# Start-up of the first layer: how many weight units are loaded in chunks with the input, which queue carries the input chunks, and the matmul order of the first four feature units

A Trainium2 kernel in Tile, reviewed for correctness before it was run.

## The reference

~~~python
import jax, jax.numpy as jnp
from jax import lax
import numpy as np
D_MODEL = 1024
BATCH = 1
SEQ = 512
DEPTH = 2
RET_HEADS = 4
RET_QK_DIM = 128
RET_V_DIM = 256
MLSTM_HEADS = 4
MLSTM_QK_DIM = 128
MLSTM_V_DIM = 256
CONV_WIDTH = 4
CHUNK = 128
D_FF = -(-8 * D_MODEL // (3 * 256)) * 256
ROPE_BASE = 10000.0
NORM_EPS = 1e-5
DEEPNORM_ALPHA = (2 * DEPTH) ** 0.25
DEEPNORM_BETA = (8 * DEPTH) ** -0.25
RET_QK = RET_HEADS * RET_QK_DIM
RET_V = RET_HEADS * RET_V_DIM
ML_QK = MLSTM_HEADS * MLSTM_QK_DIM
ML_V = MLSTM_HEADS * MLSTM_V_DIM
IN_SIZES = (RET_QK, RET_QK, RET_V, RET_V, 2 * ML_QK, ML_V, ML_V, MLSTM_HEADS, MLSTM_HEADS, D_MODEL, D_MODEL)
IN_BETA = (1.0, 1.0, DEEPNORM_BETA, 1.0, 1.0, DEEPNORM_BETA, 1.0, 1.0, 1.0, 1.0, 1.0)
IN_OFFSETS = tuple(int(o) for o in np.cumsum(IN_SIZES)[:-1])
D_IN = int(sum(IN_SIZES))
kernel_name = "retnet_mlstm_gated_hybrid_deepnorm"
def _layer_norm(x, g, b):
    xf = x.astype(jnp.float32)
    mu = xf.mean(-1, keepdims=True)
    var = jnp.square(xf - mu).mean(-1, keepdims=True)
    return ((xf - mu) * lax.rsqrt(var + NORM_EPS) * g.astype(jnp.float32) + b.astype(jnp.float32)).astype(x.dtype)
def _head_norm(h, g):
    B, S, H, d = h.shape
    mu = h.mean(-1, keepdims=True)
    var = jnp.square(h - mu).mean(-1, keepdims=True)
    hn = ((h - mu) * lax.rsqrt(var + NORM_EPS)).reshape(B, S, H * d)
    return hn * g.astype(jnp.float32)
def _rotary(x, pos):
    half = x.shape[-1] // 2
    inv_freq = ROPE_BASE ** (-jnp.arange(half, dtype=jnp.float32) / half)
    ang = pos.astype(jnp.float32)[:, None] * inv_freq[None, :]
    cos = jnp.cos(ang)[None, :, None, :]
    sin = jnp.sin(ang)[None, :, None, :]
    x1, x2 = x[..., :half], x[..., half:]
    return jnp.concatenate([x1 * cos - x2 * sin, x1 * sin + x2 * cos], axis=-1)
def _causal_depthwise_conv(x, w, b):
    C = x.shape[-1]
    y = lax.conv_general_dilated(
        x, w[:, None, :].astype(x.dtype), window_strides=(1,), padding=[(CONV_WIDTH - 1, 0)],
        dimension_numbers=('NWC', 'WIO', 'NWC'), feature_group_count=C)
    return y + b.astype(x.dtype)
def _retention(q, k, v):
    B, S, H, dk = q.shape
    dv = v.shape[-1]
    L = CHUNK
    N = S // L
    log_gamma = jnp.log(1.0 - jnp.power(2.0, -5.0 - jnp.arange(H, dtype=jnp.float32)))
    q = q.reshape(B, N, L, H, dk)
    k = k.reshape(B, N, L, H, dk)
    v = v.reshape(B, N, L, H, dv)
    idx = jnp.arange(L, dtype=jnp.float32)
    rel = idx[:, None] - idx[None, :]
    causal = rel >= 0
    decay = jnp.where(causal[None], jnp.exp(log_gamma[:, None, None] * jnp.where(causal, rel, 0.0)[None]), 0.0)
    scores = jnp.einsum('bnihd,bnjhd->bnhij', q, k) * decay[None, None]
    o_intra = jnp.einsum('bnhij,bnjhe->bnihe', scores, v)
    k_dec = k * jnp.exp(log_gamma[None, :] * (L - 1 - idx)[:, None])[None, None, :, :, None]
    kv = jnp.einsum('bnjhd,bnjhe->nbhde', k_dec, v)
    chunk_decay = jnp.exp(log_gamma * L)[None, :, None, None]
    def step(R, kv_n):
        return R * chunk_decay + kv_n, R
    _, R_prev = lax.scan(step, jnp.zeros((B, H, dk, dv), jnp.float32), kv)
    q_dec = q * jnp.exp(log_gamma[None, :] * (idx + 1.0)[:, None])[None, None, :, :, None]
    o_inter = jnp.einsum('bnihd,nbhde->bnihe', q_dec, R_prev)
    return (o_intra + o_inter).reshape(B, S, H, dv)
def _mlstm(q, k, v, i_pre, f_pre):
    B, S, H, dk = q.shape
    dv = v.shape[-1]
    L = CHUNK
    N = S // L
    k = k * (dk ** -0.5)
    q = q.reshape(B, N, L, H, dk)
    k = k.reshape(B, N, L, H, dk)
    v = v.reshape(B, N, L, H, dv)
    log_f = jax.nn.log_sigmoid(f_pre).reshape(B, N, L, H).transpose(0, 1, 3, 2)
    log_i = i_pre.reshape(B, N, L, H).transpose(0, 1, 3, 2)
    b = jnp.cumsum(log_f, axis=-1)
    b_end = b[..., -1]
    causal = jnp.tril(jnp.ones((L, L), dtype=bool))
    log_D = jnp.where(causal, b[..., :, None] - b[..., None, :] + log_i[..., None, :], -jnp.inf)
    log_w_end = b_end[..., None] - b + log_i
    m_loc = log_w_end.max(-1)
    w_end = jnp.exp(log_w_end - m_loc[..., None])
    kv = jnp.einsum('bnhs,bnshd,bnshe->nbhde', w_end, k, v)
    ksum = jnp.einsum('bnhs,bnshd->nbhd', w_end, k)
    def step(carry, inp):
        C, n, m = carry
        kv_n, ks_n, mloc_n, bend_n = inp
        m_new = jnp.maximum(bend_n + m, mloc_n)
        a = jnp.exp(bend_n + m - m_new)
        c = jnp.exp(mloc_n - m_new)
        C_new = a[..., None, None] * C + c[..., None, None] * kv_n
        n_new = a[..., None] * n + c[..., None] * ks_n
        return (C_new, n_new, m_new), (C, n, m)
    init = (jnp.zeros((B, H, dk, dv), jnp.float32), jnp.zeros((B, H, dk), jnp.float32), jnp.zeros((B, H), jnp.float32))
    _, (C_prev, n_prev, m_prev) = lax.scan(
        step, init, (kv, ksum, m_loc.transpose(1, 0, 2), b_end.transpose(1, 0, 2)))
    log_inter = b + m_prev.transpose(1, 0, 2)[..., None]
    m_row = jnp.maximum(log_D.max(-1), log_inter)
    D = jnp.exp(log_D - m_row[..., None])
    inter = jnp.exp(log_inter - m_row)
    qk = jnp.einsum('bnthd,bnshd->bnhts', q, k) * D
    num = (jnp.einsum('bnhts,bnshe->bnthe', qk, v)
           + jnp.einsum('bnthd,nbhde->bnthe', q, C_prev) * inter.transpose(0, 1, 3, 2)[..., None])
    den = qk.sum(-1) + jnp.einsum('bnthd,nbhd->bnht', q, n_prev) * inter
    denom = jnp.maximum(jnp.abs(den), jnp.exp(-m_row)).transpose(0, 1, 3, 2)[..., None]
    return (num / denom).reshape(B, S, H, dv)
def setup_inputs(seed: int = 0) -> dict:
    key = jax.random.key(seed)
    ks = jax.random.split(key, 20)
    f32 = jnp.float32
    def nrm(k, shape, scale):
        return jax.random.normal(k, shape, f32) * scale
    x = nrm(ks[0], (BATCH, SEQ, D_MODEL), 1.0)
    col_scale = jnp.concatenate([jnp.full((n,), c, f32) for n, c in zip(IN_SIZES, IN_BETA)])
    w_in = nrm(ks[1], (DEPTH, D_MODEL, D_IN), D_MODEL ** -0.5) * col_scale
    b_if = jnp.concatenate([
        nrm(ks[2], (DEPTH, MLSTM_HEADS), 0.1),
        jnp.linspace(3.0, 6.0, MLSTM_HEADS, dtype=f32)[None, :] + nrm(ks[3], (DEPTH, MLSTM_HEADS), 0.1)], axis=-1)
    b_merge = nrm(ks[4], (DEPTH, 2 * D_MODEL), 0.02)
    conv_w = nrm(ks[5], (DEPTH, CONV_WIDTH, 2 * ML_QK), CONV_WIDTH ** -0.5)
    conv_b = nrm(ks[6], (DEPTH, 2 * ML_QK), 0.02)
    ret_norm_g = 1.0 + nrm(ks[7], (DEPTH, RET_V), 0.02)
    mlstm_norm_g = 1.0 + nrm(ks[8], (DEPTH, ML_V), 0.02)
    w_proj_ret = nrm(ks[9], (DEPTH, RET_V, D_MODEL), RET_V ** -0.5 * DEEPNORM_BETA)
    w_proj_mlstm = nrm(ks[10], (DEPTH, ML_V, D_MODEL), ML_V ** -0.5 * DEEPNORM_BETA)
    w_out = nrm(ks[11], (DEPTH, D_MODEL, D_MODEL), D_MODEL ** -0.5 * DEEPNORM_BETA)
    ln1_g = 1.0 + nrm(ks[12], (DEPTH, D_MODEL), 0.02)
    ln1_b = nrm(ks[13], (DEPTH, D_MODEL), 0.02)
    w_gate_up = nrm(ks[14], (DEPTH, D_MODEL, 2 * D_FF), D_MODEL ** -0.5)
    w_down = nrm(ks[15], (DEPTH, D_FF, D_MODEL), D_FF ** -0.5 * DEEPNORM_BETA)
    ln2_g = 1.0 + nrm(ks[16], (DEPTH, D_MODEL), 0.02)
    ln2_b = nrm(ks[17], (DEPTH, D_MODEL), 0.02)
    return {"x": x, "w_in": w_in, "b_if": b_if, "b_merge": b_merge, "conv_w": conv_w, "conv_b": conv_b,
            "ret_norm_g": ret_norm_g, "mlstm_norm_g": mlstm_norm_g, "w_proj_ret": w_proj_ret,
            "w_proj_mlstm": w_proj_mlstm, "w_out": w_out, "ln1_g": ln1_g, "ln1_b": ln1_b,
            "w_gate_up": w_gate_up, "w_down": w_down, "ln2_g": ln2_g, "ln2_b": ln2_b}
def reference(x, w_in, b_if, b_merge, conv_w, conv_b, ret_norm_g, mlstm_norm_g, w_proj_ret,
              w_proj_mlstm, w_out, ln1_g, ln1_b, w_gate_up, w_down, ln2_g, ln2_b):
    B, S, _ = x.shape
    dt = x.dtype
    f32 = jnp.float32
    pos = jnp.arange(S, dtype=jnp.int32)
    for l in range(DEPTH):
        proj = x @ w_in[l]
        (r_q, r_k, r_v, r_g, m_qk, m_v, m_o, m_i, m_f, g_a, g_b) = jnp.split(proj, IN_OFFSETS, axis=-1)
        rq = _rotary(r_q.astype(f32).reshape(B, S, RET_HEADS, RET_QK_DIM), pos)
        rk = _rotary(r_k.astype(f32).reshape(B, S, RET_HEADS, RET_QK_DIM), pos) * (RET_QK_DIM ** -0.5)
        rv = r_v.astype(f32).reshape(B, S, RET_HEADS, RET_V_DIM)
        o_ret = _head_norm(_retention(rq, rk, rv), ret_norm_g[l]) * jax.nn.silu(r_g.astype(f32))
        y_ret = o_ret.astype(dt) @ w_proj_ret[l]
        qk_c = jax.nn.silu(_causal_depthwise_conv(m_qk, conv_w[l], conv_b[l])).astype(f32)
        mq = qk_c[..., :ML_QK].reshape(B, S, MLSTM_HEADS, MLSTM_QK_DIM)
        mk = qk_c[..., ML_QK:].reshape(B, S, MLSTM_HEADS, MLSTM_QK_DIM)
        mv = m_v.astype(f32).reshape(B, S, MLSTM_HEADS, MLSTM_V_DIM)
        i_pre = m_i.astype(f32) + b_if[l, :MLSTM_HEADS].astype(f32)
        f_pre = m_f.astype(f32) + b_if[l, MLSTM_HEADS:].astype(f32)
        o_ml = _head_norm(_mlstm(mq, mk, mv, i_pre, f_pre), mlstm_norm_g[l]) * jax.nn.sigmoid(m_o.astype(f32))
        y_ml = o_ml.astype(dt) @ w_proj_mlstm[l]
        gate_a = jax.nn.sigmoid(g_a + b_merge[l, :D_MODEL])
        gate_b = jax.nn.sigmoid(g_b + b_merge[l, D_MODEL:])
        mix = (gate_a * y_ret + gate_b * y_ml) @ w_out[l]
        x = _layer_norm(DEEPNORM_ALPHA * x + mix, ln1_g[l], ln1_b[l])
        gu = x @ w_gate_up[l]
        hidden = jax.nn.silu(gu[..., :D_FF]) * gu[..., D_FF:]
        x = _layer_norm(DEEPNORM_ALPHA * x + hidden @ w_down[l], ln2_g[l], ln2_b[l])
    return x
_drawn_inputs = setup_inputs
def setup_inputs(seed=0):
    import zlib
    import numpy as np
    out = dict(_drawn_inputs(seed))
    spreads = {}
    factors = {'b_merge': 8.0, 'conv_b': 8.0, 'ret_norm_g': 34.419, 'mlstm_norm_g': 35.781}
    for name, (base, spread) in spreads.items():
        noise = np.random.default_rng([zlib.crc32(name.encode()), seed]).standard_normal(out[name].shape)
        drawn = base * np.exp(spread * noise) if base else spread * noise
        out[name] = __import__('jax').numpy.asarray(drawn.astype(out[name].dtype))
    for name, factor in factors.items():
        out[name] = (out[name] * factor).astype(out[name].dtype)
    return out
~~~

## The kernel before

This version passed the check below.

Parts that the change does not touch are left out, as marked.

~~~python
import math
from collections import deque
from contextlib import ExitStack
import concourse.bass as bass
import concourse.tile as tile
from concourse import mybir
from concourse.masks import make_identity
from concourse._compat import with_exitstack
F32 = mybir.dt.float32
F32R = mybir.dt.float32r
AF = mybir.ActivationFunctionType
ALU = mybir.AluOpType
P = 128
S = 512
DM = 1024
NB = S // P
L = 2
NH = 4
DK = 128
DV = 256
KT = DM // P
DFF = 2816
FT = DFF // P
EPS = 1e-5
ALPHA = (2 * L) ** 0.25
KSCALE = DK ** -0.5
O_RQ, O_RK, O_RV, O_RG, O_MQK, O_MV, O_MO, O_I, O_F, O_GA, O_GB = (
    0, 512, 1024, 2048, 3072, 4096, 5120, 6144, 6148, 6152, 7176)
C_BM, C_CW, C_CB, C_RG, C_MG, C_BIF, C_KW, C_N = 0, 16, 48, 56, 64, 72, 73, 81
NRING = 5
NRAW = 5
NFIRST = 3
LOOK = 4
NWARM = 8
UNIT = 1024
DOWN0 = [(2 * i, 2 * i + 1) for i in range(FT // 2)]
DOWN1 = DOWN0
QUAD_BLOCKS = ((0, 0), (1, 1), (0, 1), (1, 0))
QUAD_OPS = ("B11", "B22", "T1", "T3", "T2", "B21", "T4")
def layer_plan():
    plan = []
    def feat(w, col):
        plan.append(("F", w, col))
    def tok(w, col, kts):
        for kk in kts:
            plan.append(("T", w, kk, col))
    k8 = [(2 * i, 2 * i + 1) for i in range(KT // 2)]
    for p in range(2):
        for h in (2 * p, 2 * p + 1):
            feat("in", O_RQ + h * P)
            feat("in", O_RK + h * P)
        if p == 0:
            feat("if", 0)
        tok("in", O_RV + p * 512, k8)
        tok("in", O_RG + p * 512, k8)
    for p in range(2):
        for h in (2 * p, 2 * p + 1):
            feat("in", O_MQK + h * P)
            feat("in", O_MQK + 512 + h * P)
        tok("in", O_MV + p * 512, k8)
        tok("in", O_MO + p * 512, k8)
    for w, col in (("in", O_GA), ("in", O_GB), ("ret", 0), ("ml", 0)):
        for m in range(8):
            feat(w, col + m * P)
    for c in range(2):
        tok("out", c * 512, k8)
    for j in range(2):
        feat("gu", j * P)
        feat("gu", DFF + j * P)
    for j in range(2, FT, 2):
        for c in (0, DFF):
            feat("gu", c + j * P)
            feat("gu", c + (j + 1) * P)
    tok("down", 0, DOWN0)
    tok("down", 512, DOWN1)
    return plan
NUNIT = len(layer_plan())
QUADS = [layer_plan().index(("F", w, c + j * P)) for w, c, js in (("in", O_MQK, (0, 2)), ("in", O_GA, (0, 4)),
                                                                  ("in", O_GB, (0, 4)), ("gu", 0, range(2, FT, 2))) for j in js]
UNIT_IF = layer_plan().index(("F", "if", 0))
@with_exitstack
def decoder_trunk(ctx: ExitStack, tc: tile.TileContext, wall, xT_in, x_in, pvec, lnp, rtab, out):
    nc = tc.nc
    ctx.enter_context(tc.manual_schedule(engines={mybir.EngineType.PE, mybir.EngineType.SP}))
    cst = ctx.enter_context(tc.tile_pool(name="cst", bufs=1))
    big = ctx.enter_context(tc.tile_pool(name="big", bufs=1))
    wp = ctx.enter_context(tc.tile_pool(name="wp", bufs=NRING))
    reg = ctx.enter_context(tc.tile_pool(name="reg", bufs=1))
    sm = ctx.enter_context(tc.tile_pool(name="sm", bufs=2))
    dr = ctx.enter_context(tc.tile_pool(name="dr", bufs=1, space=bass.MemoryType.DRAM))
    psm = ctx.enter_context(tc.tile_pool(name="psm", bufs=4, space=bass.MemoryType.PSUM))
    psa = ctx.enter_context(tc.tile_pool(name="psa", bufs=4, space=bass.MemoryType.PSUM))
    def main_bank():
        return psm.tile([P, 512], F32, tag="m", name="pm")
    def aux_bank():
        return psa.tile([P, 512], F32, tag="a", name="pa")
    def scratch(shape, name):
        return reg.tile(shape, F32, tag="sc", name=name, bufs=4)
    def bigpair(which, name):
        h = big.tile([P, KT, S], F32R, tag=f"{which}h", name=f"{name}h")
        l = big.tile([P, KT, S], F32R, tag=f"{which}l", name=f"{name}l")
# ... lines 102 to 105 left out
    for l in range(L):
        i = 0
        while i < NUNIT:
            n, m = len(loads), l * NUNIT + i
            if i in QUADS:
                loads += [(m, kc) for kc in QUAD_BLOCKS]
                operands += [(o, n) for o in QUAD_OPS]
                i += 4
            else:
                loads.append((m, None))
                operands.append(("I" if i == UNIT_IF else "P", n))
                i += 1
    total = len(operands)
# ... lines 119 to 125 left out
    def issue_dma(n):
        while state["dma"] < min(n, len(loads)):
            i = state["dma"]
            m, kc = loads[i]
            r = wp.tile([P, UNIT], F32, tag="raw", name="wraw", bufs=NRAW)
            if kc is None:
                nc.sync.dma_start(r, wall[m])
            else:
                nc.sync.dma_start(pairs(r), block(m, kc))
            raw_t[i] = r
            state["dma"] += 1
# ... lines 137 to 153 left out
    def hi_to(n):
        while state["hi"] < min(n, total, state["used"] + NRING):
            i = state["hi"]
            sum_to(i + 1)
            hi = wp.tile([P, UNIT], F32R, tag="hi", name="whi")
# ... lines 159 to 161 left out
    def prep_to(n):
        while state["prep"] < min(n, total, state["used"] + NRING):
# ... lines 164 to 166 left out
            hi, r = prep_t[i][0], sum_t.pop(i)
            lo = None
            if kind == "I":
                half = lambda t: t.rearrange("p (k m) -> p k m", k=KT)[:, :, P // 2 :]
                lo_of(half(hi), half(r), half(hi))
            else:
                lo = wp.tile([P, UNIT], F32R, tag="lo", name="wlo")
                lo_of(lo, r, hi)
            prep_t[i].append(lo)
            state["prep"] += 1
            if kind == "T3":
# ... lines 178 to 195 left out
    SLOW = 5
# ... lines 197 to 208 left out
    def drain():
        while side:
            slot()
    def feat_mms(pm, w, xh, xl, c0, c1, slots=True):
        hi = w[0].rearrange("p (k m) -> p k m", k=KT)
        lo = w[1].rearrange("p (k m) -> p k m", k=KT)
        for k in range(KT):
            nc.tensor.matmul(pm[:, c0:c1], lhsT=hi[:, k], rhs=xh[:, k, c0:c1], start=(k == 0), stop=False)
            nc.tensor.matmul(pm[:, c0:c1], lhsT=hi[:, k], rhs=xl[:, k, c0:c1], start=False, stop=False)
            nc.tensor.matmul(pm[:, c0:c1], lhsT=lo[:, k], rhs=xh[:, k, c0:c1], start=False, stop=(k == KT - 1))
            if slots and k % 2 == 1:
                slot()
    def feat(xh, xl, evac):
        w = take()
        pm = main_bank()
        feat_mms(pm, w, xh, xl, 0, S)
        used()
        evac(pm)
    def feat_if(xh, xl, evac):
        w = take()
        pm = main_bank()
        hi = w[0].rearrange("p (k m) -> p k m", k=KT)
        for k in range(KT):
            nc.tensor.matmul(pm, lhsT=hi[:, k], rhs=xh[:, k], start=(k == 0), stop=False)
            nc.tensor.matmul(pm, lhsT=hi[:, k], rhs=xl[:, k], start=False, stop=(k == KT - 1))
            if k % 4 == 3:
                slot()
        used()
        evac(pm)
    def feat_split(xh, xl, evacs, between):
        ws = [take() for _ in evacs]
        pms = [main_bank() for _ in evacs]
        for n, (pm, w) in enumerate(zip(pms, ws)):
            feat_mms(pm, w, xh, xl, 0, S // 2, False)
            between(n)
        for pm, w, ev in zip(pms, ws, evacs):
            feat_mms(pm, w, xh, xl, S // 2, S)
            used()
            ev(pm)
    def quad(xh, xl, sh, sl, ev):
        t1, t2 = slice(0, S // 2), slice(S // 2, S)
        banks = {n: main_bank() if n != "b" else aux_bank() for n in "aecdb"}
        x1, x2 = slice(0, 4), slice(4, 8)
        for name, act, bank, first in (("p1", (x1, t1), "a", True), ("p3", 3, "e", True), ("p5", 0, "c", True),
                                       ("p7", 2, "d", True), ("p6", 1, "b", True), ("p2", (x2, t1), "a", False),
                                       ("p4", (x2, t2), "d", False)):
            w = take()
            hi, lo = (t.rearrange("p (j k m) -> p j k m", j=2, k=4) for t in w)
            if isinstance(act, int):
                ah, al = sh[:, act], sl[:, act]
            else:
                ah, al = xh[:, act[0], act[1]], xl[:, act[0], act[1]]
            for j in range(2):
                pm = banks[bank][:, j * 256 : (j + 1) * 256]
                for k in range(4):
                    go = first and j == 0 and k == 0
                    for n, (x, y) in enumerate(((hi, ah), (hi, al), (lo, ah))):
                        nc.tensor.matmul(pm, lhsT=x[:, j, k], rhs=y[:, k], start=go and n == 0,
                                         stop=j == 1 and k == 3 and n == 2, skip_group_check=not first)
                slot()
            state["used"] += 1
            n = state["used"]
            prep_to(n + 4)
            late = ev(name, banks)
            hi_to(n + 5)
            sum_to(n + 6)
            if late:
                late()
    def first_units(evacs):
        ws = [take() for _ in evacs[:NFIRST]]
        pms = [main_bank() for _ in ws]
        for k in range(KT):
            for pm, w in zip(pms, ws):
                hi = w[0].rearrange("p (k m) -> p k m", k=KT)
                lo = w[1].rearrange("p (k m) -> p k m", k=KT)
                nc.tensor.matmul(pm, lhsT=hi[:, k], rhs=xh[:, k], start=(k == 0), stop=False)
                nc.tensor.matmul(pm, lhsT=lo[:, k], rhs=xh[:, k], start=False, stop=False)
                nc.tensor.matmul(pm, lhsT=hi[:, k], rhs=xl[:, k], start=False, stop=(k == KT - 1))
        for pm, ev in zip(pms, evacs):
            used()
            ev(pm)
        for ev in evacs[NFIRST:]:
            feat(xh, xl, ev)
    def tok_mm(pm, w, j, sh, sl, k, b, first, last):
        hi = w[0].rearrange("p (k m) -> p k m", k=2)
        lo = w[1].rearrange("p (k m) -> p k m", k=2)
        a = slice(b * P, (b + 1) * P)
        nc.tensor.matmul(pm, lhsT=sh(k)[:, a], rhs=hi[:, j], start=first, stop=False)
        nc.tensor.matmul(pm, lhsT=sl(k)[:, a], rhs=hi[:, j], start=False, stop=False)
        nc.tensor.matmul(pm, lhsT=sh(k)[:, a], rhs=lo[:, j], start=False, stop=last)
    def tok_units(pms, sh, sl, kts, first, last, evac=None, ahead=None):
        for n, kk in enumerate(kts):
            if ahead:
                ahead(kk[0])
            w = take()
            for b in range(NB):
                for j, k in enumerate(kk):
                    tok_mm(pms[b], w, j, sh, sl, k, b, first and n == 0 and j == 0,
                           last and n == len(kts) - 1 and j == 1)
                if last and n == len(kts) - 1 and evac:
                    evac(b, pms[b])
                if b == NB - 1:
                    used()
                slot()
    def tok_blocks(pms, sh, sl, kts, first, evac, within):
        ws = [take() for _ in kts]
        for b in range(NB):
            for n, kk in enumerate(kts):
                for j, k in enumerate(kk):
                    tok_mm(pms[b], ws[n], j, sh, sl, k, b, first and n == 0 and j == 0,
                           n == len(kts) - 1 and j == 1)
                if b == NB - 1:
                    used()
                if n == 0:
                    within(b)
            evac(b, pms[b])
    ordered = {mybir.EngineType.Activation, mybir.EngineType.DVE, mybir.EngineType.Pool}
    K8 = [(2 * i, 2 * i + 1) for i in range(KT // 2)]
    ident = cst.tile([P, P], F32, name="ident")
    make_identity(nc, ident)
    zero = cst.tile([P, P], F32, name="zero")
    nc.vector.memset(zero, 0.0)
    warm = main_bank()
    for _ in range(NWARM):
        nc.tensor.matmul(warm[:, :P], lhsT=zero, rhs=zero, start=True, stop=True)
    nhalf = cst.tile([P, NB], F32, name="nhalf")
    nc.vector.memset(nhalf, -0.5)
    pvs = []
    for l in range(L):
        pv = cst.tile([P, C_N], F32, name=f"pv{l}")
        nc.gpsimd.dma_start(pv, pvec[l])
        pvs.append(pv)
    xh, xl = bigpair("A", "x0")
    cur = "A"
    firsts = []
    for i in range(NFIRST):
        firsts.append([wp.tile([P, UNIT], F32, tag="raw", name="wraw", bufs=NRAW),
                       wp.tile([P, UNIT], F32R, tag="hi", name="whi"), wp.tile([P, UNIT], F32R, tag="lo", name="wlo")])
    k0 = 0
    for n in (1, 1, 2, 2, 2):
        t = scratch([P, n, S], "xraw")
        ks, cs = slice(k0, k0 + n), slice(k0 * P, (k0 + n) * P)
        nc.sync.dma_start(t, xT_in[:, ks, :])
        for i, (r, hi, lo) in enumerate(firsts):
            nc.sync.dma_start(r[:, cs], wall[i][:, cs])
        if k0 == 0:
            nc.vector.tensor_copy(xh[:, ks, :], t)
        else:
            nc.scalar.copy(xh[:, ks, :], t)
        lo_of(xl[:, ks, :], t, xh[:, ks, :])
        for r, hi, lo in firsts:
            nc.scalar.copy(hi[:, cs], r[:, cs])
            lo_of(lo[:, cs], r[:, cs], hi[:, cs])
        k0 += n
    for i, (r, hi, lo) in enumerate(firsts):
        prep_t[i] = (hi, lo)
    state["dma"] = state["sum"] = state["hi"] = state["prep"] = NFIRST
    tab = reg.tile([P, 6, S], F32, tag="tab", name="rtab")
    nc.sync.dma_start(tab[:, 0:2], rtab[:, 0:2])
    issue_dma(NFIRST + 1)
    nc.sync.dma_start(tab[:, 2:6], rtab[:, 2:6])
    issue_dma(NFIRST + NRAW - 1)
    x_tok = x_in
    def rstd_of(var, n):
        ve = sm.tile([P, NB], F32, tag="ve", name="ve")
        rs = sm.tile([P, NB], F32, tag="rs", name="rs")
        nc.vector.tensor_scalar(out=ve[:, :n], in0=var, scalar1=EPS, scalar2=None, op0=ALU.add)
        nc.gpsimd.tensor_tensor(out=rs[:, :n], in0=ve[:, :n], in1=nhalf[:, :n], op=ALU.pow)
        return rs
    HC = S // 2
    W1 = HC + P
    O_KS, O_QD, O_ST = 4 * W1, 4 * W1 + 4 * P, 4 * W1 + 4 * P + 2 * HC
    NPP = O_ST + 2 * (DV + 2)
    def scores(qk, hh, box, mult, key_weight, query_weight):
        pp = reg.tile([P, NPP], F32R, tag="pp", name="pp")
        box[0] = pp
        q, k = qk[:, 2 * hh], qk[:, 2 * hh + 1]
        for c in range(2):
            pa = aux_bank()
            t0, t1, t2 = c * HC, c * HC + P, (c + 1) * HC
            nc.tensor.matmul(pa[:, :HC], lhsT=k[:, t0:t1], rhs=q[:, t0:t2], start=True, stop=True)
            nc.tensor.matmul(pa[:, HC:W1], lhsT=k[:, t1:t2], rhs=q[:, t1:t2], start=True, stop=True)
            pf = scratch([P, W1], "pf")
            mult(pf, pa, c)
            hi, lo = pp[:, 2 * c * W1 : (2 * c + 1) * W1], pp[:, (2 * c + 1) * W1 : (2 * c + 2) * W1]
            nc.scalar.copy(hi, pf)
            lo_of(lo, pf, hi)
            yield
        pa = aux_bank()
        for j in range(2):
            nc.tensor.transpose(pa[:, j * P : (j + 1) * P], k[:, j * P : (j + 1) * P], ident)
        kw = key_weight()
        for j in range(2):
            src, o = pa[:, j * P : (j + 1) * P], O_KS + 2 * j * P
            nc.scalar.activation(pp[:, o : o + P], src, AF.Copy, scale=kw[j])
            nc.vector.scalar_tensor_tensor(out=pp[:, o + P : o + 2 * P], in0=src, scalar=kw[j],
                                           in1=pp[:, o : o + P].bitcast(F32), op0=ALU.mult, op1=ALU.subtract)
        qf = scratch([P, HC], "qf")
        query_weight(qf, q[:, HC:])
        hi, lo = pp[:, O_QD : O_QD + HC], pp[:, O_QD + HC : O_QD + 2 * HC]
        nc.scalar.copy(hi, qf)
        lo_of(lo, qf, hi)
        yield
    def three(pa, a, b, first, last):
        nc.tensor.matmul(pa, lhsT=a[0], rhs=b[0], start=first, stop=False)
        nc.tensor.matmul(pa, lhsT=a[0], rhs=b[1], start=False, stop=False)
        nc.tensor.matmul(pa, lhsT=a[1], rhs=b[0], start=False, stop=last)
    def weighted(box, vh, vl, hh, nv, done):
        pp = box[0]
# ... lines 418 to 426 left out
        for i in range(NB):
            c, e = i // 2, i % 2
            pa = aux_bank()
            w = [(0, e * P)] + ([(1, HC)] if e else [])
            for n, (j, o) in enumerate(w):
                three(pa[:, :nv], cut(2 * c * W1 + o, P, W1), val(2 * c + j), n == 0, c == 0 and n == e)
            if c:
                three(pa[:, :nv], cut(O_QD + e * P, P, HC), st, False, True)
            done(i, pa)
            yield
    def head_norms(oo, p, gt, gain, od):
        rss, mvs = [], []
        for hh in range(2):
            mv = sm.tile([P, NB, 2], F32, tag="mv", name="mv")
            for b in range(NB):
                st = sm.tile([P, 6], F32, tag="st", name="st")
# ... lines 443 to 459 left out
        for hh in range(2):
            m = 2 * (2 * p + hh)
            t = scratch([P, 2, S], "ot")
            for f in range(2):
                pa = aux_bank()
                for b in range(NB):
                    nc.tensor.transpose(pa[:, b * P : (b + 1) * P], oo[:, hh, b, f * P : (f + 1) * P], ident)
                nc.scalar.activation(t[:, f], pa, AF.Copy, scale=gain[:, m + f : m + f + 1])
                yield
            nc.gpsimd.dma_start(od[:, m : m + 2], t)
            yield
    def fetch(od, his, los):
        for i in range(4):
# ... lines 473 to 476 left out
            yield
            hi, lo = (x[i // 2][:, 2 * i % 4 : 2 * i % 4 + 2] for x in (his, los))
            nc.scalar.copy(hi, t)
            yield
            yield
            lo_of(lo, t, hi)
            yield
    class Halves:
        def __init__(self, ts):
            self.ts = ts
        def __getitem__(self, a):
            return self.ts[a[1] // 4][:, a[1] % 4, a[2]] if len(a) == 3 else self.ts[a[1] // 4][:, a[1] % 4]
    def sum_views(which, name):
        return tuple(t.rearrange("p (s m) (c t) -> p s (m c) t", s=4, c=2) for t in bigpair(which, name))
    def input_sums(xh, xl, sh, sl):
        t1, t2 = slice(0, S // 2), slice(S // 2, S)
        for m in range(4):
            t = scratch([P, 2, S], "xs")
            for i in range(2):
                nc.gpsimd.tensor_tensor(out=t[:, i], in0=xh[:, m + 4 * i].bitcast(F32), in1=xl[:, m + 4 * i].bitcast(F32), op=ALU.add)
            yield
            f = scratch([P, 4, S // 2], "sf")
# ... lines 499 to 508 left out
    for l in range(L):
        pv = pvs[l]
        oth = "B" if cur == "A" else "A"
        if l > 0:
            tab = reg.tile([P, 6, S], F32, tag="tab", name="rtab")
            nc.gpsimd.dma_start(tab, rtab)
        xs = sum_views(oth, f"xs{l}")
        od = [dr.tile([P, KT, S], F32, tag=f"od{i}", name="od") for i in range(2)]
        def rot_evac(dst):
            def ev(pm):
                t = scratch([P, S], "rt")
                nc.vector.tensor_tensor(out=dst, in0=pm, in1=tab[:, 0], op=ALU.mult)
                nc.vector.tensor_tensor(out=t[0:64], in0=pm[64:128], in1=tab[0:64, 1], op=ALU.mult)
                nc.vector.tensor_tensor(out=t[64:128], in0=pm[0:64], in1=tab[64:128, 1], op=ALU.mult)
                nc.gpsimd.tensor_tensor(out=dst, in0=dst, in1=t, op=ALU.add)
            return ev
        def split_evac(vh, vl, hh, b, src):
            nc.scalar.copy(vh, src)
            lo_of(vl, src, vh)
        rows = reg.tile([P, 4, S], F32, tag="oo", name="rows")
        cols = sm.tile([P, NB, 36], F32, tag="cols", name="cols", bufs=1)
        en = sm.tile([P, NB, NH], F32, tag="en", name="en", bufs=1)
        md = dr.tile([NH, S + 1], F32, tag="md", name="md")
        def if_evac(pm):
            F = slice(32, 36)
# ... lines 534 to 551 left out
            mp = sm.tile([4, 1], F32, tag="mp", name="mp")
# ... lines 553 to 562 left out
        def if_cols():
            r3 = rows[:, 3]
            pa = aux_bank()
            for b in range(NB):
                nc.tensor.transpose(pa[:, b * 36 : (b + 1) * 36], r3[0:36, b * P : (b + 1) * P], ident[0:36, 0:36])
            nc.vector.tensor_copy(cols, pa[:, : NB * 36].rearrange("p (b c) -> p b c", b=NB))
            nc.scalar.activation(en, cols[:, :, 32:36], AF.Exp)
            yield
        for p in range(2):
            if p == 1:
                slow.append(input_sums(xh, xl, *xs))
            qk = reg.tile([P, 4, S], F32, tag="qk", name="rqk")
            rots = [rot_evac(qk[:, i]) for i in range(4)]
            if p == 0 and l > 0:
                feat_split(xh, xl, rots, between)
            elif p == 0:
                first_units(rots)
            else:
                for ev in rots:
                    feat(xh, xl, ev)
            if p == 0:
                feat_if(xh, xl, if_evac)
            boxes = [[None], [None]]
            def ret_weights(h):
# ... lines 587 to 600 left out
            vh = reg.tile([P, NB, 2, DV], F32R, tag="vh", name="rvh")
            vl = reg.tile([P, NB, 2, DV], F32R, tag="vl", name="rvl")
            def v_evac(b, pm, vh=vh, vl=vl):
                src = pm.rearrange("p (h d) -> p h d", h=2)
                nc.scalar.copy(vh[:, b], src)
                lo_of(vl[:, b], src, vh[:, b])
            tok_units([main_bank() for _ in range(NB)], lambda k: xh[:, k], lambda k: xl[:, k], K8, True, True, v_evac)
            oo = reg.tile([P, 2, NB, DV], F32, tag="oo", name="roo")
            def o_done(hh, oo=oo):
# ... lines 610 to 616 left out
            gt = reg.tile([P, NB, 2 * DV], F32, tag="gt", name="rgt")
            def g_evac(b, pm, gt=gt):
                nc.scalar.activation(gt[:, b], pm, AF.Silu)
            tok_units([main_bank() for _ in range(NB)], lambda k: xh[:, k], lambda k: xl[:, k], K8, True, True, g_evac)
            drain()
            gain = pv[:, C_RG : C_RG + 8]
            side.append(head_norms(oo, p, gt, gain, od[0]))
        negm = reg.tile([P, NH, S + 1], F32, tag="tab", name="negm")
# ... lines 625 to 635 left out
        def conv_ev(qk):
            t = {}
            part = lambda i, h: qk[:, 2 * i : 2 * i + 2, h * HC : (h + 1) * HC]
            two = lambda bank: bank.rearrange("p (j t) -> p j t", j=2)
            def ev(name, banks):
                if name == "p1":
                    t["u"] = scratch([P, 2, 2, HC], "mu")
# ... lines 643 to 655 left out
                elif name == "p4":
                    nc.vector.tensor_tensor(out=part(0, 1), in0=two(banks["d"]), in1=t["u"][:, 0], op=ALU.add)
            return ev
        for p in range(2):
            qk = reg.tile([P, 4, S], F32, tag="qk", name="mqk")
            with tc.manual_schedule(engines=ordered):
                quad(xh, xl, *xs, conv_ev(qk))
            for i in range(4):
                conv(qk[:, i], (i % 2) * 4 + 2 * p + i // 2)
            side.append(rest(7))
            boxes = [[None], [None]]
            def ml_weights(h):
                nm = negm[:, h]
                def mult(o, a, c):
                    for j in range(2):
                        x = slice(0, HC) if j == 0 else slice(HC, W1)
                        nc.vector.tensor_scalar(out=o[:, x], in0=nm[:, c * HC + j * P : (c + 1) * HC],
                                                scalar1=cols[:, 2 * c + j, h : h + 1], scalar2=0.0,
# ... lines 674 to 679 left out
                def key_weight():
                    kw = sm.tile([P, 2], F32, tag="kw", name="kw")
# ... lines 682 to 688 left out
            vh = reg.tile([P, NB, 2, DV + 2], F32R, tag="vh", name="mvh")
            vl = reg.tile([P, NB, 2, DV + 2], F32R, tag="vl", name="mvl")
            nc.gpsimd.memset(vh[:, :, :, DV : DV + 2].bitcast(F32), 1.0)
            nc.gpsimd.memset(vl[:, :, :, DV : DV + 2].bitcast(F32), 0.0)
            def v_evac(b, pm, vh=vh, vl=vl):
                src = pm.rearrange("p (h d) -> p h d", h=2)
                nc.scalar.copy(vh[:, b, :, :DV], src)
                lo_of(vl[:, b, :, :DV], src, vh[:, b, :, :DV])
            tok_units([main_bank() for _ in range(NB)], lambda k: xh[:, k], lambda k: xl[:, k], K8, True, True, v_evac)
            oo = reg.tile([P, 2, NB, DV], F32, tag="oo", name="moo")
            def o_done(hh, h, oo=oo):
                def done(i, pa):
                    dn = sm.tile([P, 4], F32, tag="dn", name="dn")
# ... lines 702 to 712 left out
            gt = reg.tile([P, NB, 2 * DV], F32, tag="gt", name="mgt")
            def g_evac(b, pm, gt=gt):
                nc.scalar.activation(gt[:, b], pm, AF.Sigmoid)
            tok_units([main_bank() for _ in range(NB)], lambda k: xh[:, k], lambda k: xl[:, k], K8, True, True, g_evac)
            drain()
            gain = pv[:, C_MG : C_MG + 8]
            side.append(head_norms(oo, p, gt, gain, od[1]))
        tab = reg.tile([P, 6, S], F32, tag="tab", name="sg_tab")
        sga0, sgb0 = reg.tile([P, 4, S], F32, tag="qk", name="sga"), reg.tile([P, 6, S], F32, tag="pp", name="sgb")
        sga = [(sga0[:, m] if m < 4 else tab[:, m - 4]) for m in range(8)]
        sgb = [(sgb0[:, m] if m < 6 else tab[:, m - 2]) for m in range(8)]
        def gate_ev(sg, base, m):
            t = {}
            def sigmoid(src, i, half):
                for j in range(2):
                    n = m + 2 * i + j
                    nc.scalar.activation(sg[n][:, half * HC : (half + 1) * HC], src[:, j * HC : (j + 1) * HC], AF.Sigmoid,
                                         bias=pv[:, C_BM + base + n : C_BM + base + n + 1])
            def ev(name, banks):
                two = lambda n: t.setdefault(n, scratch([P, 2, S], n))
                if name == "p1":
# ... lines 734 to 746 left out
                elif name == "p4":
# ... lines 748 to 752 left out
                    return rest
            return ev
        with tc.manual_schedule(engines=ordered):
            assert not slow
            for m in (0, 4):
                quad(xh, xl, *xs, gate_ev(sga, 0, m))
            drain()
            orh = [reg.tile([P, 4, S], F32R, tag=t, name="orh") for t in ("vh", "vl")]
            orl = [reg.tile([P, 4, S], F32R, tag=t, name="orl") for t in ("gt", "oo")]
            side.append(fetch(od[0], orh, orl))
            for m in (0, 4):
                quad(xh, xl, *xs, gate_ev(sgb, 8, m))
            drain()
        def ya_evac(m):
            def ev(pm):
                nc.vector.tensor_tensor(out=sga[m], in0=pm, in1=sga[m], op=ALU.mult)
            return ev
        omh, oml = bigpair(oth, f"om{l}")
        side.append(fetch(od[1], [omh[:, :4], omh[:, 4:]], [oml[:, :4], oml[:, 4:]]))
        for m in range(8):
            feat(Halves(orh), Halves(orl), ya_evac(m))
        drain()
        xr = []
# ... lines 776 to 780 left out
        def mix_evac(m):
            def ev(pm):
                s = sgb[m]
                nc.vector.tensor_tensor(out=s, in0=pm, in1=s, op=ALU.mult)
                nc.vector.tensor_tensor(out=s, in0=s, in1=sga[m], op=ALU.add)
                nc.scalar.copy(mxh[:, m], s)
                lo_of(mxl[:, m], s, mxh[:, m])
            return ev
        for m in range(8):
            feat(omh, oml, mix_evac(m))
        gb = reg.tile([P, 2, DM], F32, tag="pp", name="gb1")
        nc.gpsimd.dma_start(gb, lnp[l, 0:2].unsqueeze(0).broadcast_to([P, 2, DM]))
        def block_norm(b, y, st, gb, dst):
            mv = sm.tile([P, 2], F32, tag="lmv", name="lmv")
# ... lines 795 to 800 left out
            for c in range(2):
# ... lines 802 to 804 left out
                if dst is out:
                    nc.sync.dma_start(dst[b * P : (b + 1) * P, a], y[:, a])
            if dst is not out:
                nc.gpsimd.dma_start(dst[b * P : (b + 1) * P, :], y)
        def block_flip(b, y, nxt):
            nh, nl, xf = nxt
            for c in range(2):
                pa = aux_bank()
                for k in range(4):
                    m = 4 * c + k
                    nc.tensor.transpose(pa[:, k * P : (k + 1) * P], y[:, m * P : (m + 1) * P], ident)
                a = (slice(None), slice(4 * c, 4 * c + 4), slice(b * P, (b + 1) * P))
                src = pa.rearrange("p (k t) -> p k t", k=4)
# ... lines 818 to 821 left out
        def norm_evacs(xr, gb, dst, nxt):
            sts = [sm.tile([P, 2, 6], F32, tag=f"ls{b}", name="ls", bufs=1) for b in range(NB)]
            def half(c):
                def ev(b, pm):
                    a = slice(c * 512, (c + 1) * 512)
                    nc.vector.scalar_tensor_tensor(out=xr[b][:, a], in0=xr[b][:, a], scalar=ALPHA, in1=pm,
                                                   op0=ALU.mult, op1=ALU.add)
                    nc.vector.bn_stats(sts[b][:, c], xr[b][:, a])
                    if c == 1:
                        block_norm(b, xr[b], sts[b], gb, dst)
                return ev
            def within(b):
                if nxt is not None and b >= 2:
# ... lines 835 to 839 left out
        x1d = dr.tile([S, DM], F32, tag="x1d", name="x1d")
        x1h, x1l = bigpair(oth, f"x1{l}")
        xf = [reg.tile([P, 4, S], F32, tag=t, name=f"xf_{t}") for t in ("qk", "tab")]
# ... lines 843 to 846 left out
        NHF = 19
        hf_t = {}
        def hidden(j):
            tag = ("vh", "vl", "gt", "oo", "qk")[j // 4]
            if tag not in hf_t:
                hf_t[tag] = reg.tile([P, 4, S], F32, tag=tag, name=f"hf_{tag}")
            return hf_t[tag], j % 4
        gates = {}
        def gate_ev(j):
            def ev(pm):
                s = scratch([P, S], "sl")
                nc.scalar.activation(s, pm, AF.Silu)
                gates[j] = s
            return ev
        def up_ev(j):
            def ev(pm):
                t, i = hidden(j)
                nc.vector.tensor_tensor(out=t[:, i], in0=gates.pop(j), in1=pm, op=ALU.mult)
            return ev
        sh, sl = sum_views(cur, f"s{l}")
        def sums():
# ... lines 868 to 870 left out
            for i, (a, b, op) in ((0, (a21, a22, ALU.subtract)), (1, (0, a11, ALU.subtract)),
                                  (3, (1, a12, ALU.add)), (2, (a11, a21, ALU.subtract))):
                f[i] = scratch([P, 4, S // 2], "sf")
                nc.vector.tensor_tensor(out=f[i], in0=f[a] if isinstance(a, int) else a, in1=b, op=op)
            for i in (3, 0, 2, 1):
                nc.scalar.copy(sh[:, i], f[i])
# ... lines 877 to 882 left out
        late = reg.tile([P, 6, S], F32R, tag="tab", name="hd_late")
        whole = []
        def quad_ev(j):
            t = {}
            def products(up, g):
                nc.scalar.activation(g[:, 1], g[:, 1], AF.Silu)
                up, g = (x.rearrange("p h (j t) -> p j h t", j=2) for x in (up, g))
                for i in range(2):
                    if j + i < NHF:
                        w, n = hidden(j + i)
                        w = w[:, n].rearrange("p (h t) -> p h t", h=2)
                        nc.gpsimd.tensor_tensor(out=w, in0=up[:, i], in1=g[:, i], op=ALU.mult)
                    else:
                        n = 2 * (j + i - NHF)
                        nc.gpsimd.tensor_tensor(out=up[:, i], in0=up[:, i], in1=g[:, i], op=ALU.mult)
                        hh, hl = (late[:, n + q].rearrange("p (h t) -> p h t", h=2) for q in range(2))
                        whole.append((hh, hl, up[:, i]))
            def ev(name, banks):
                two = lambda n: t.setdefault(n, scratch([P, 2, S], n))
                if name == "p1":
# ... lines 903 to 915 left out
                elif name == "p4":
                    nc.vector.tensor_tensor(out=t["qc"][:, 1], in0=banks["d"], in1=t["qa"][:, 0], op=ALU.add)
                    return lambda: products(t["qb"], t["qc"])
            return ev
        with tc.manual_schedule(engines=ordered):
            for j in range(2, FT, 2):
# ... lines 922 to 927 left out
        def split_hidden(n):
            while place["next"] < min(n, NHF):
                j = place["next"]
                if j == 0:
                    place["pp"] = reg.tile([P, 6, S], F32R, tag="pp", name="hd_pp")
                elif j == 3:
                    place["big"] = bigpair(cur, f"h{l}")
                elif j >= 11 and j % 2 == 1:
                    tag = ("vh", "vl", "gt", "oo")[(j - 11) // 2]
                    place["reg"] = reg.tile([P, 4, S], F32R, tag=tag, name=f"hd_{tag}")
                if j < 3:
                    hh, hl = place["pp"][:, 2 * j], place["pp"][:, 2 * j + 1]
                elif j < 11:
                    hh, hl = (t[:, j - 3] for t in place["big"])
                else:
                    n0 = (j - 11) % 2 * 2
                    hh, hl = place["reg"][:, n0], place["reg"][:, n0 + 1]
# ... lines 945 to 959 left out
        else:
            nxt = (*bigpair(oth, f"x2{l}"), None)
            dst = dr.tile([S, DM], F32, tag="x2d", name="x2d")
# ... lines 963 to 967 left out
        tok_units([aux_bank() for _ in range(NB)], hh_, hl_, DOWN0, True, True, ev0, lambda k: split_hidden(k + 6))
        pms = [main_bank() for _ in range(NB)]
        gb[0] = reg.tile([P, 2, DM], F32, tag="qk", name="gb2")
        nc.gpsimd.dma_start(gb[0], lnp[l, 2:4].unsqueeze(0).broadcast_to([P, 2, DM]))
        tok_units(pms, hh_, hl_, DOWN1[:7], True, False)
        tok_blocks(pms, hh_, hl_, DOWN1[7:], False, ev1, within)
        if not last:
            xh, xl, _ = nxt
            x_tok = dst
            cur = oth
def _layout(inputs):
# ... lines 979 to 984 left out
    for l in range(L):
        for i, u in enumerate(plan):
            if u[0] == "F" and u[1] == "if":
                v = wall[l, i].reshape(P, KT, P)
                for base, col in ((0, O_I), (32, O_F), (64, O_I), (96, O_F)):
                    v[:, :, base : base + NH] = w_in[l, :, col : col + NH].reshape(KT, P, NH).transpose(1, 0, 2)
            elif u[0] == "F":
                a = mats[u[1]][l, :, u[2] : u[2] + P]
                wall[l, i] = a.reshape(KT, P, P).transpose(1, 0, 2).reshape(P, UNIT)
            else:
                k0 = u[2][0]
                a = mats[u[1]][l, k0 * P : (k0 + 2) * P, u[3] : u[3] + 512]
# ... lines 997 to 1016 left out
    HC = S // 2
# ... lines 1018 to 1025 left out
    return {
        "wall": wall.reshape(L * NUNIT, P, UNIT),
        "xt": np.ascontiguousarray(x.T.reshape(KT, P, S).transpose(1, 0, 2)),
        "xtok": np.ascontiguousarray(x),
        "pvec": pvec,
# ... lines 1031 to 1033 left out
def kernel(**inputs):
    import concourse.bacc as bacc
    from concourse.bass_utils import run_bass_kernel_spmd
    arrays = _layout(inputs)
    nc = bacc.Bacc("TRN2", target_bir_lowering=False, num_devices=1)
    args = [nc.dram_tensor(k, v.shape, mybir.dt.from_np(v.dtype), kind="ExternalInput").ap() for k, v in arrays.items()]
    o = nc.dram_tensor("y", (S, DM), F32, kind="ExternalOutput").ap()
# ... lines 1041 to 1045 left out
~~~

## The change

The opening of the kernel is limited by the arrival of the input and the first weights, so all four rotary feature units, instead of three, are now computed as the chunks land. The input arrives in six smaller chunks, and the single-row-block ones are issued from the Activation queue so that the SP queue can spend its issue time on weights. The four units share the first half of the contraction in an interleaved order. Each then finishes its second half on its own, so that its rotary evacuation and the preparation of later weights start while the next unit is still multiplying.

~~~diff
--- before.py
+++ after.py
@@ -28,9 +28,9 @@
     0, 512, 1024, 2048, 3072, 4096, 5120, 6144, 6148, 6152, 7176)
 C_BM, C_CW, C_CB, C_RG, C_MG, C_BIF, C_KW, C_N = 0, 16, 48, 56, 64, 72, 73, 81
 NRING = 5
 NRAW = 5
-NFIRST = 3
+NFIRST = 4
 LOOK = 4
 NWARM = 8
 UNIT = 1024
 DOWN0 = [(2 * i, 2 * i + 1) for i in range(FT // 2)]
@@ -276,20 +276,22 @@
                 late()
     def first_units(evacs):
         ws = [take() for _ in evacs[:NFIRST]]
         pms = [main_bank() for _ in ws]
-        for k in range(KT):
+        def mms(pm, w, k):
+            hi = w[0].rearrange("p (k m) -> p k m", k=KT)
+            lo = w[1].rearrange("p (k m) -> p k m", k=KT)
+            nc.tensor.matmul(pm, lhsT=hi[:, k], rhs=xh[:, k], start=(k == 0), stop=False)
+            nc.tensor.matmul(pm, lhsT=lo[:, k], rhs=xh[:, k], start=False, stop=False)
+            nc.tensor.matmul(pm, lhsT=hi[:, k], rhs=xl[:, k], start=False, stop=(k == KT - 1))
+        for k in range(KT // 2):
             for pm, w in zip(pms, ws):
-                hi = w[0].rearrange("p (k m) -> p k m", k=KT)
-                lo = w[1].rearrange("p (k m) -> p k m", k=KT)
-                nc.tensor.matmul(pm, lhsT=hi[:, k], rhs=xh[:, k], start=(k == 0), stop=False)
-                nc.tensor.matmul(pm, lhsT=lo[:, k], rhs=xh[:, k], start=False, stop=False)
-                nc.tensor.matmul(pm, lhsT=hi[:, k], rhs=xl[:, k], start=False, stop=(k == KT - 1))
-        for pm, ev in zip(pms, evacs):
+                mms(pm, w, k)
+        for pm, w, ev in zip(pms, ws, evacs):
+            for k in range(KT // 2, KT):
+                mms(pm, w, k)
             used()
             ev(pm)
-        for ev in evacs[NFIRST:]:
-            feat(xh, xl, ev)
     def tok_mm(pm, w, j, sh, sl, k, b, first, last):
         hi = w[0].rearrange("p (k m) -> p k m", k=2)
         lo = w[1].rearrange("p (k m) -> p k m", k=2)
         a = slice(b * P, (b + 1) * P)
@@ -344,12 +346,12 @@
     for i in range(NFIRST):
         firsts.append([wp.tile([P, UNIT], F32, tag="raw", name="wraw", bufs=NRAW),
                        wp.tile([P, UNIT], F32R, tag="hi", name="whi"), wp.tile([P, UNIT], F32R, tag="lo", name="wlo")])
     k0 = 0
-    for n in (1, 1, 2, 2, 2):
+    for n in (1, 1, 1, 1, 2, 2):
         t = scratch([P, n, S], "xraw")
         ks, cs = slice(k0, k0 + n), slice(k0 * P, (k0 + n) * P)
-        nc.sync.dma_start(t, xT_in[:, ks, :])
+        (nc.scalar if n == 1 else nc.sync).dma_start(t, xT_in[:, ks, :])
         for i, (r, hi, lo) in enumerate(firsts):
             nc.sync.dma_start(r[:, cs], wall[i][:, cs])
         if k0 == 0:
             nc.vector.tensor_copy(xh[:, ks, :], t)
~~~

## The check

The check is the build for the chip, then a run in the instruction-level simulator with its race detector on. The run must end, and the outputs must be finite and agree with the reference within bounds. The ways it can end:

A. it passes
B. a data race: two accesses to the same memory (SBUF, PSUM or DRAM) that nothing orders, a PSUM bank conflict among them
C. a semaphore race: a wait that different increments can meet, or an increment or clear that is not ordered with a wait and can change what the wait sees
D. deadlock or hang: instructions wait on each other for ever, whether the build finds the cycle, the simulator stops, or the run times out
E. NaN or inf turns up in an output or on the way
F. wrong values: finite, but they differ from the reference by more than the check allows
G. a read of memory that was never written or still holds another tile's data, or an access out of bounds
H. the build refuses the kernel: no space, an operand or instruction that the hardware rules do not allow, or a check of the builder such as low-precision accumulation
I. the chip stops the program with an error

## The review, before the run

**Weight ring, the riskiest place.** `firsts` now holds four `raw`, four `hi` and four `lo` tiles, and each tag has five slots (`NRING = 5`, `NRAW = 5`). Operands 0 to 3 are all plain units. `UNIT_IF` is index 4, so the unit without a `lo` tile is not caught up in `firsts`. `state["dma"] = state["sum"] = state["hi"] = state["prep"] = NFIRST` stays consistent, because loads and operands are one to one up to there.

`issue_dma(NFIRST + 1)` puts load 4 in the fifth raw slot. `issue_dma(NFIRST + NRAW - 1)` goes to 8, so loads 5, 6 and 7 reuse the slots of raw 0, 1 and 2. The last readers of those tiles are the `lo_of(lo[:, cs], r[:, cs], hi[:, cs])` calls traced earlier. Those calls depend only on DMAs earlier in SP order, so SP cannot block itself.

**`used()` between units.** It now runs while units 1 to 3 still have matmuls to come. After the first call the bound `state["used"] + NRING` is 6. Index 4 takes the fifth `hi` slot, and index 5 can take only the slot of `hi` 0. All 24 matmuls of unit 0 are emitted before that call (12 in the shared half, 12 in its own). The same holds for each later unit, so no slot is asked for before its last reader in PE order. For `lo`, index 4 allocates none, index 5 takes the fifth slot and index 6 the slot of `lo` 0.

**PSUM.** `pms` now takes four banks of a four-bank pool from which `warm` also drew. `warm` has no accessor after the warm-up matmuls, so the fourth tile's first write follows them on the same engine. `tok_units` and `feat_split` already hold four main banks at once, so `warm` was evidently released before too. `feat_if` then needs a fifth tile. It waits for the rotary evacuation of unit 0, whose inputs are the stopped bank and `tab[:, 0:2]`, loaded earlier on SP. There is no cycle.

**Accumulation groups.** Each unit has its own bank. `start` is set only at k = 0 on the first product and `stop` only at k = 7 on the last. The split 0..3 then 4..7 visits every k once, with the three products in the old order, so the sums of units 0 to 2 are unchanged. Unit 3 formerly went through `feat`, with products ordered hi·xh, hi·xl, lo·xh; only fp32 rounding can differ.

**Input chunks.** 1+1+1+1+2+2 = 8 = `KT`, and `k0` advances by `n`, so `xh`, `xl` and all weight columns are written in full. There are six `xraw` tiles on four `sc` slots. The four Activation-queue DMAs get fresh slots. The fifth and sixth, on SP, wait for the copies and `lo_of` of chunks 0 and 1. The shared matmuls need chunks 0 to 3 and the rest need chunks 4 and 5.

**DMA on the Activation queue.** This is a plain fp32 copy with no cast; the Trainium skill's page "DMA: Bandwidth & Descriptors" allows plain copies from that queue. Activation is not in the outer `manual_schedule`, so its order is the scheduler's. Its copies read `t` and `r` through tracked dependencies, and SP never waits for something that sits behind a later SP instruction. Two hardware-queue issuers sharing tracked completion semaphores is the new element here and deserves the least trust. SP alone already kept many DMAs in flight under the same tracking.

**Dropped code.** `evacs[NFIRST:]` would now be empty, so removing the `feat` loop loses nothing. Its `slot()` calls had no queued side work in layer 0, p = 0. `zip(pms, ws, evacs)` has four of each. `mms` reads `xh` and `xl` from the enclosing scope, still the layer-0 pair. No tag grows: `[P, 2, S]` remains the largest `xraw`.

Chances: A 0.93, B 0.01, C 0.01, D 0.025, E 0.002, F 0.006, G 0.006, H 0.01, I 0.001.
Forecast: A

## The result

The version passed the check. It also gave the right result on a Trainium2 chip.

## Which parts matter

Each of these was run through the same check:

- the change without its part at lines 280 to 291 (from `for k in range(KT):`) of the kernel before: passed the check
- the change without its part at lines 348 to 351 (from `for n in (1, 1, 2, 2, 2):`) of the kernel before: passed the check

## Why

The change passed the check and also gave the right result on a Trainium2 chip. Two partial versions passed as well. One kept the old body of `first_units` (the part at lines 280 to 291 left out). The other kept the old five chunks, all issued from SP (the part at lines 348 to 351 left out). So the matmul order and the chunk schedule do not lean on each other. `NFIRST = 4` was in both runs.

**PSUM banks.** `pms = [main_bank() for _ in ws]` now takes four tiles from `psm`, which has `bufs=4`. The warm-up tile from the same pool comes first in PE order and nothing reads it later. The next main bank is the one in `feat_if`, placed after `first_units` in the code. By then unit 0's evacuation has been traced, and all that unit's matmuls stand earlier on PE. The wait therefore points backward.

**Accumulation.** `mms` keeps `start=(k == 0)` on the first product and `stop=(k == KT - 1)` on the last. The loops `range(KT // 2)` and `range(KT // 2, KT)` cover 0 to 7 once, and each unit owns a bank. The Trainium skill's page "PSUM — Partial Sum Buffer" says that a matmul with the first-in-group flag clears the written bits and overwrites. On the chip, starting the second loop with `start=True` would thus have dropped k = 0 to 3 and given wrong values (not run).

**Which weights finish which bank.** The second loop reads `for pm, w, ev in zip(pms, ws, evacs):`. Without `w` and `ws` in that line, `w` would still hold the last unit's weights from the shared loop. Units 0 to 2 would then finish with the wrong weights, and Python would raise no error (not run).

**Weight slots.** The four `hi`, `lo` and `raw` tiles of `firsts` fit five slots. `used()` for a unit comes after all 24 of its matmuls. After the first call the bound in `hi_to` and `prep_to` is 1 + `NRING` = 6. Index 4 takes the fifth `hi` slot, and index 5 needs one that only unit 0 has finished with.

**Count of first units.** `for ev in evacs[NFIRST:]` is gone, and layer 0 passes four rotary evacuations. Four units with four evacuations is exact. With the new body and `NFIRST = 3`, the fourth rotary block of `qk` would never be written, and `feat_if` would take operand 3 in place of `UNIT_IF`, index 4 (not run).

**Input chunks.** `(1, 1, 1, 1, 2, 2)` sums to 8, the value of `KT`. A tuple one entry short would leave the last columns of `xh`, `xl`, `hi` and `lo` unwritten (not run). There are six `xraw` tiles on the four slots of `sc`. The last two are loaded on SP and must wait until earlier chunks have been copied and subtracted. Those earlier chunks need their own Activation-queue loads, which come earlier in the code, take fresh slots and need no data from SP. On Activation such a load can stand behind weight copies of earlier chunks, but in code order those need only SP loads that come before the waiting one. In code order SP's wait thus has no way back to itself.

**Two issuing queues.** Tile generates the semaphore for each load. The copy and `lo_of` of a chunk depend on the tile `t`, whichever engine issued its DMA. No printed line relies on SP and Activation loads finishing in a set order.

The evidence does not settle whether the change is faster, since no timing is shown. No run has `NFIRST = 4` with both other parts left out. The bodies of `take`, `used` and `slot` are not printed, so the argument about slots rests on the bounds in `hi_to` and `prep_to` and on the passing runs.

## On a chip

The simulator pass leaves open how loads issued from SP and Activation interleave and complete on a chip. The Trainium skill's page "DMA: Bandwidth & Descriptors" says that they share the same 16 engines and that only the full completion increment shows the data has landed. The one chip run reported gave the right result, and nothing shown tells how timing varies from run to run.

## The review in hindsight

The forecast of A was right. The step that decided it was the count of rings against the new number of first units: "All 24 matmuls of unit 0 are emitted before that call". With the bound of 6 from `state["used"] + NRING`, that closes a place where the earlier `used()` calls could have asked for a slot whose last reader was still to come. The PSUM step, four banks held and `feat_if` needing a fifth, also placed the waiter after the holder's evacuation in code order.

One user of a shared tag was left out. `rot_evac` takes its `t = scratch([P, S], "rt")` from the same four `sc` slots as the `xraw` chunks, so the evacuation that frees unit 0's bank also depends on chunk tiles being released. The review gives that evacuation's inputs as "the stopped bank and `tab[:, 0:2]`" only. The conclusion survives: those chunks are read by copies and `lo_of` calls traced earlier, and unit 0's second-half matmuls already need the last chunks' results.

## What to carry to other kernels

When more units are started together, recount every ring and bank pool they share: tiles held at once, slots, and the next tile that will ask for one. When an accumulation loop is cut in two, check that the start flag falls only on the first matmul of the whole sum and that the second loop rebinds every per-unit name. If a fallback loop for the remaining units is removed, check that the constant now equals the number of units.
